# PSUM bank order of the attention phase, and the fill matmuls that prepare the output-projection banks

A Trainium2 kernel in Tile, reviewed for correctness before it was run.

## The reference

~~~python
import jax, jax.numpy as jnp
from jax import lax
import numpy as np
D_MODEL = 1024
BATCH = 1
SEQ = 1024
DEPTH = 1
CHUNK = 64
Q_BLOCK = 128
NORM_EPS = 1e-6
GDN_HEADS = 4
GDN_HEAD_DIM = 128
GDN_WIDTH = GDN_HEADS * GDN_HEAD_DIM
CONV_WIDTH = 4
MLA_HEADS = 8
MLA_NOPE_DIM = 64
MLA_ROPE_DIM = 32
MLA_V_DIM = 64
MLA_Q_RANK = 256
MLA_KV_RANK = 128
MLA_WIDTH = MLA_HEADS * MLA_V_DIM
ROPE_THETA = 10000.0
MIX_WIDTH = GDN_WIDTH + MLA_WIDTH
D_FF = 4 * D_MODEL
IN_SIZES = (GDN_WIDTH, GDN_WIDTH, GDN_WIDTH, GDN_WIDTH, GDN_HEADS, GDN_HEADS,
            MLA_Q_RANK, MLA_KV_RANK, MLA_ROPE_DIM)
IN_WIDTH = 4 * GDN_WIDTH + 2 * GDN_HEADS + MLA_Q_RANK + MLA_KV_RANK + MLA_ROPE_DIM
kernel_name = "hybrid_gdn_mla_sandwich_block"
def rms_norm(x, gain):
    xf = x.astype(jnp.float32)
    y = xf * lax.rsqrt(jnp.mean(xf * xf, axis=-1, keepdims=True) + NORM_EPS)
    return (y * gain.astype(jnp.float32)).astype(x.dtype)
def l2_norm(x):
    xf = x.astype(jnp.float32)
    return xf * lax.rsqrt(jnp.sum(xf * xf, axis=-1, keepdims=True) + NORM_EPS)
def causal_depthwise_conv(x, w):
    k = w.shape[0]
    return lax.conv_general_dilated(
        x, w[:, None, :].astype(x.dtype), window_strides=(1,), padding=[(k - 1, 0)],
        dimension_numbers=("NWC", "WIO", "NWC"), feature_group_count=x.shape[-1])
def rope_angles(positions):
    inv_freq = ROPE_THETA ** (-jnp.arange(0, MLA_ROPE_DIM, 2, dtype=jnp.float32) / MLA_ROPE_DIM)
    ang = positions.astype(jnp.float32)[..., None] * inv_freq
    return jnp.cos(ang), jnp.sin(ang)
def apply_rope(x, cos, sin):
    xf = x.astype(jnp.float32)
    x1, x2 = jnp.split(xf, 2, axis=-1)
    return jnp.concatenate([x1 * cos - x2 * sin, x2 * cos + x1 * sin], axis=-1).astype(x.dtype)
def gated_delta_rule(q, k, v, beta, log_a):
    b, s, h, dk = q.shape
    dv = v.shape[-1]
    n = s // CHUNK
    def chunks(t):
        t = t.reshape((b, n, CHUNK, h) + t.shape[3:])
        return jnp.moveaxis(t, 3, 1)
    q, k, v = chunks(q), chunks(k), chunks(v)
    beta, log_a = chunks(beta), chunks(log_a)
    g = jnp.cumsum(log_a, axis=-1)
    idx = jnp.arange(CHUNK)
    strict = idx[:, None] > idx[None, :]
    causal = idx[:, None] >= idx[None, :]
    gdiff = g[..., :, None] - g[..., None, :]
    decay_strict = jnp.exp(jnp.where(strict, gdiff, -jnp.inf))
    decay_causal = jnp.exp(jnp.where(causal, gdiff, -jnp.inf))
    k_beta = k * beta[..., None]
    a_mat = jnp.einsum("bhnid,bhnjd->bhnij", k_beta, k) * decay_strict
    eye = jnp.eye(CHUNK, dtype=jnp.float32)
    t_inv = lax.linalg.triangular_solve(eye + a_mat, jnp.broadcast_to(eye, a_mat.shape),
                                        left_side=True, lower=True)
    u = t_inv @ (v * beta[..., None])
    w = t_inv @ (k_beta * jnp.exp(g)[..., None])
    p = jnp.einsum("bhnid,bhnjd->bhnij", q, k) * decay_causal
    q_dec = q * jnp.exp(g)[..., None]
    g_last = g[..., -1]
    k_dec = k * jnp.exp(g_last[..., None] - g)[..., None]
    def step(state, xs):
        q_c, k_c, u_c, w_c, p_c, gl = xs
        v_new = u_c - jnp.einsum("bhcd,bhde->bhce", w_c, state)
        o = (jnp.einsum("bhcd,bhde->bhce", q_c, state)
             + jnp.einsum("bhij,bhje->bhie", p_c, v_new))
        state = state * jnp.exp(gl)[..., None, None] + jnp.einsum("bhcd,bhce->bhde", k_c, v_new)
        return state, o
    xs = tuple(jnp.moveaxis(t, 2, 0) for t in (q_dec, k_dec, u, w, p, g_last))
    state0 = jnp.zeros((b, h, dk, dv), jnp.float32)
    _, o = lax.scan(step, state0, xs)
    return jnp.transpose(o, (1, 0, 3, 2, 4)).reshape(b, s, h, dv)
def gated_deltanet_group(q, k, v, gate, a_logit, b_logit, conv_w, a_log, dt_bias, out_norm):
    bsz, s, _ = q.shape
    qkv = jax.nn.silu(causal_depthwise_conv(jnp.concatenate([q, k, v], axis=-1), conv_w))
    q, k, v = jnp.split(qkv, 3, axis=-1)
    q = l2_norm(q.reshape(bsz, s, GDN_HEADS, GDN_HEAD_DIM)) * (GDN_HEAD_DIM ** -0.5)
    k = l2_norm(k.reshape(bsz, s, GDN_HEADS, GDN_HEAD_DIM))
    v = v.reshape(bsz, s, GDN_HEADS, GDN_HEAD_DIM).astype(jnp.float32)
    beta = jax.nn.sigmoid(b_logit.astype(jnp.float32))
    log_a = -jnp.exp(a_log.astype(jnp.float32)) * jax.nn.softplus(
        a_logit.astype(jnp.float32) + dt_bias.astype(jnp.float32))
    o = gated_delta_rule(q, k, v, beta, log_a)
    g = jax.nn.silu(gate.astype(jnp.float32)).reshape(bsz, s, GDN_HEADS, GDN_HEAD_DIM)
    o = rms_norm(o, out_norm) * g
    return o.reshape(bsz, s, GDN_WIDTH).astype(gate.dtype)
def mla_group(c_q, c_kv, k_rope, cos, sin, q_norm, w_q_up, kv_norm, w_kv_up):
    b, s, _ = c_q.shape
    dqk = MLA_NOPE_DIM + MLA_ROPE_DIM
    q = (rms_norm(c_q, q_norm) @ w_q_up).reshape(b, s, MLA_HEADS, dqk)
    q_nope, q_rope = q[..., :MLA_NOPE_DIM], q[..., MLA_NOPE_DIM:]
    kv = (rms_norm(c_kv, kv_norm) @ w_kv_up).reshape(b, s, MLA_HEADS, MLA_NOPE_DIM + MLA_V_DIM)
    k_nope, v = kv[..., :MLA_NOPE_DIM], kv[..., MLA_NOPE_DIM:]
    q_rope = apply_rope(q_rope, cos[:, :, None, :], sin[:, :, None, :])
    k_rope = apply_rope(k_rope, cos, sin)
    q = jnp.concatenate([q_nope, q_rope], axis=-1)
    k = jnp.concatenate(
        [k_nope, jnp.broadcast_to(k_rope[:, :, None, :], (b, s, MLA_HEADS, MLA_ROPE_DIM))], axis=-1)
    scale = dqk ** -0.5
    n_blk = s // Q_BLOCK
    q_blocks = jnp.moveaxis(q.reshape(b, n_blk, Q_BLOCK, MLA_HEADS, dqk), 1, 0)
    key_chunk = jnp.arange(s) // CHUNK
    def attend(xs):
        q_b, blk = xs
        q_chunk = (blk * Q_BLOCK + jnp.arange(Q_BLOCK)) // CHUNK
        scores = jnp.einsum("bqhd,bkhd->bhqk", q_b, k,
                            preferred_element_type=jnp.float32) * scale
        mask = key_chunk[None, :] <= q_chunk[:, None]
        probs = jax.nn.softmax(jnp.where(mask, scores, -jnp.inf), axis=-1).astype(v.dtype)
        return jnp.einsum("bhqk,bkhd->bqhd", probs, v)
    o = lax.map(attend, (q_blocks, jnp.arange(n_blk)))
    return jnp.moveaxis(o, 0, 1).reshape(b, s, MLA_WIDTH)
def setup_inputs(seed: int = 0) -> dict:
    key = jax.random.key(seed)
    ks = jax.random.split(key, 20)
    f32 = jnp.float32
    def normal(k, shape, fan_in):
        return jax.random.normal(k, shape, f32) * (fan_in ** -0.5)
    def gain(k, shape):
        return 1.0 + 0.1 * jax.random.normal(k, shape, f32)
    x = jax.random.normal(ks[0], (BATCH, SEQ, D_MODEL), f32)
    offsets = jax.random.randint(ks[1], (BATCH, 1), 0, 4096)
    positions = (offsets + jnp.arange(SEQ)[None, :]).astype(jnp.int32)
    a_log = jnp.log(jax.random.uniform(ks[2], (DEPTH, GDN_HEADS), f32, 1.0, 16.0))
    dt = jnp.exp(jax.random.uniform(ks[3], (DEPTH, GDN_HEADS), f32,
                                    float(np.log(1e-3)), float(np.log(1e-1))))
    dt_bias = dt + jnp.log(-jnp.expm1(-dt))
    return {
        "x": x,
        "positions": positions,
        "mix_pre_norm": gain(ks[4], (DEPTH, D_MODEL)),
        "w_in": normal(ks[5], (DEPTH, D_MODEL, IN_WIDTH), D_MODEL),
        "conv_w": normal(ks[6], (DEPTH, CONV_WIDTH, 3 * GDN_WIDTH), CONV_WIDTH),
        "a_log": a_log,
        "dt_bias": dt_bias,
        "gdn_out_norm": gain(ks[7], (DEPTH, GDN_HEAD_DIM)),
        "q_norm": gain(ks[8], (DEPTH, MLA_Q_RANK)),
        "w_q_up": normal(ks[9], (DEPTH, MLA_Q_RANK, MLA_HEADS * (MLA_NOPE_DIM + MLA_ROPE_DIM)), MLA_Q_RANK),
        "kv_norm": gain(ks[10], (DEPTH, MLA_KV_RANK)),
        "w_kv_up": normal(ks[11], (DEPTH, MLA_KV_RANK, MLA_HEADS * (MLA_NOPE_DIM + MLA_V_DIM)), MLA_KV_RANK),
        "w_out": normal(ks[12], (DEPTH, MIX_WIDTH, D_MODEL), MIX_WIDTH),
        "mix_post_norm": gain(ks[13], (DEPTH, D_MODEL)),
        "ffn_pre_norm": gain(ks[14], (DEPTH, D_MODEL)),
        "w_up": normal(ks[15], (DEPTH, D_MODEL, D_FF), D_MODEL),
        "w_down": normal(ks[16], (DEPTH, D_FF, D_MODEL), D_FF),
        "ffn_post_norm": gain(ks[17], (DEPTH, D_MODEL)),
    }
def reference(x, positions, mix_pre_norm, w_in, conv_w, a_log, dt_bias, gdn_out_norm,
              q_norm, w_q_up, kv_norm, w_kv_up, w_out, mix_post_norm,
              ffn_pre_norm, w_up, w_down, ffn_post_norm):
    cos, sin = rope_angles(positions)
    offsets = [int(o) for o in np.cumsum(IN_SIZES)[:-1]]
    for l in range(DEPTH):
        h = rms_norm(x, mix_pre_norm[l])
        proj = h @ w_in[l]
        gq, gk, gv, gg, ga, gb, cq, ckv, kr = jnp.split(proj, offsets, axis=-1)
        o_gdn = gated_deltanet_group(gq, gk, gv, gg, ga, gb, conv_w[l], a_log[l],
                                     dt_bias[l], gdn_out_norm[l])
        o_mla = mla_group(cq, ckv, kr, cos, sin, q_norm[l], w_q_up[l], kv_norm[l], w_kv_up[l])
        mixed = jnp.concatenate([o_gdn.astype(x.dtype), o_mla.astype(x.dtype)], axis=-1) @ w_out[l]
        x = x + rms_norm(mixed, mix_post_norm[l])
        h = rms_norm(x, ffn_pre_norm[l])
        f = jnp.square(jax.nn.relu(h @ w_up[l])) @ w_down[l]
        x = x + rms_norm(f, ffn_post_norm[l])
    return x
_drawn_inputs = setup_inputs
def setup_inputs(seed=0):
    import zlib
    import numpy as np
    out = dict(_drawn_inputs(seed))
    spreads = {}
    factors = {'q_norm': 3.767}
    for name, (base, spread) in spreads.items():
        noise = np.random.default_rng([zlib.crc32(name.encode()), seed]).standard_normal(out[name].shape)
        drawn = base * np.exp(spread * noise) if base else spread * noise
        out[name] = __import__('jax').numpy.asarray(drawn.astype(out[name].dtype))
    for name, factor in factors.items():
        out[name] = (out[name] * factor).astype(out[name].dtype)
    return out
~~~

## The kernel before

This version passed the check below.

Parts that the change does not touch are left out, as marked.

~~~python
from contextlib import ExitStack
import numpy as np
import concourse.bass as bass
from concourse import mybir
from concourse.masks import make_identity
F32 = mybir.dt.float32
F32R = mybir.dt.float32r
I32 = mybir.dt.int32
AF = mybir.ActivationFunctionType
ALU = mybir.AluOpType
AX = mybir.AxisListType
PSUM = bass.MemoryType.PSUM
DRAM = bass.MemoryType.DRAM
P = 128
T = 1024
D = 1024
KT = D // P
NT = T // P
HALF = 512
EPS = 1e-6
GH = 4
DK = 128
MH = 8
NPAIR = MH // 2
ROPE = 32
DQK = 96
FF = 4096
NPR = FF // (2 * P)
NFILL = NPR // 2
NLAST = 424
NEG = -1.0e30
INV_FREQ = (np.float32(10000.0) ** (-np.arange(0, ROPE, 2, dtype=np.float32) / np.float32(ROPE))).astype(np.float32)
TWO_PI = (6.28125, 0.0019350051879882812, 3.0199158e-07)
C_QN, C_KVN, C_ON, C_ALOG, C_DT, C_CONV = 0, 2, 3, 4, 8, 12
NCOL = C_CONV + 48
NB = 9
class Weave:
# ... lines 38 to 49 left out
    def run(self, tasks):
        state = [[g, self.t] for g in tasks]
        while state:
# ... lines 53 to 76 left out
            if y is None:
                state.pop(i)
            else:
                state[i][1] = y if isinstance(y, str) or y[0] == "need" else self.t if lat is None else done
# ... lines 81 to 84 left out
def build(tc, a, out):
    nc = tc.nc
    mm = nc.tensor.matmul
    transpose = nc.tensor.transpose
    const_stack, right_stack, left_stack = ExitStack(), ExitStack(), ExitStack()
    def pool(stack, name, side="left", **kw):
        return stack.enter_context(tc.tile_pool(name=name, bufs=1, side=side, reuse_waits="tile", **kw))
    cp = pool(const_stack, "const")
    wp = pool(const_stack, "stream")
    pool(const_stack, "edge", side="right").tile([P, 120], F32, name="edge")
    ps_stack = ExitStack()
    pp = []
    def psum_pool(name, **bufs):
        ps_stack.close()
        pp[:] = [ps_stack.enter_context(tc.tile_pool(name=name, bufs=1, space=PSUM, reuse_waits="tile")), bufs]
        for tag in bufs:
            psum2("order") if tag == "ps2" else psum("order", tag)
    dp = const_stack.enter_context(tc.tile_pool(name="dram", bufs=1, space=DRAM))
    def psum(name, tag="ps"):
        return pp[0].tile([P, HALF], F32, name=name, tag=tag, bufs=pp[1][tag])
    def psum2(name):
        return pp[0].tile([P, 2, HALF], F32, name=name, tag="ps2", bufs=pp[1]["ps2"])
    cp.tile([P, 96], F32, name="edge_b")
    ident = cp.tile([P, P], F32, name="ident")
    make_identity(nc, ident)
    ones = cp.tile([P, P], F32, name="ones")
    nc.vector.memset(ones, 1.0)
    cols = cp.tile([P, NCOL], F32, name="cols")
    cp.tile([P, 32], F32, name="edge_c")
# ... lines 114 to 116 left out
    def small(shape, name, bufs=2):
        return cur[0].tile([P] + list(shape), F32, name=name, tag=name, bufs=bufs)
# ... lines 119 to 138 left out
    def after(later, earlier, why):
        dep = mybir.DependencyInfo(mybir.DependencyClass.NoSync, mybir.DependencyReason.DATA)
        tc.add_manual_dep(later, earlier.name, dep, reason=why)
# ... lines 142 to 146 left out
    def load_raw(src, width):
        raw = wp.tile([P, width], F32, name="raw", tag="raw", bufs=3)
        load_chained(raw, src)
        return raw
    def stream_pair(width):
        return tuple(wp.tile([P, width], F32R, name=x, tag=x, bufs=3) for x in ("whi", "wlo"))
# ... lines 153 to 160 left out
    def mm3(ps, lhs, rhs, start, stop, **kw):
        mm(ps, lhs[0], rhs[0], start=start, stop=False, **kw)
        mm(ps, lhs[0], rhs[1], start=False, stop=False, **kw)
        mm(ps, lhs[1], rhs[0], start=False, stop=stop, **kw)
    def cut(pair, *idx):
        return tuple(t[idx] for t in pair)
    def scratch(name, *shape):
        return dp.tile(list(shape), F32, name=name)
# ... lines 169 to 185 left out
    d_act = [scratch(f"d_act{u}", 7, P, D) for u in range(NPR // 2)]
    psum_pool("psA", ps=5, pj=3)
    R = ExitStack()
    rp = pool(R, "hT", side="right")
    L = ExitStack()
    cur[0] = lp = pool(L, "gdn")
    LB = ExitStack()
    lbp = pool(LB, "work")
    W = Weave({"a": 12, "b": NB})
    def atile(name, dt=F32):
        W.live["a"] += 1
        return lp.tile([P, T], dt, name=name, tag="a", bufs=12)
    def btile(name, dt=F32):
        W.live["b"] += 1
        return lbp.tile([P, T], dt, name=name, tag="b", bufs=NB)
    def free(tag, n=1):
        W.live[tag] -= n
    def half_tile(name):
        return lp.tile([P, HALF], F32, name=name, tag="hf", bufs=3)
# ... lines 205 to 208 left out
    upper = lp.tile([P, P], F32, name="upper")
    nc.gpsimd.affine_select(upper, ones, pattern=[[1, P]], compare_op=ALU.is_ge, fill=0.0, base=0, channel_multiplier=-1)
    neg = lp.tile([P, P], F32, name="neg")
    lp.tile([P, 56], F32, name="edge_w")
    nc.gpsimd.memset(neg, 0.0)
    nc.gpsimd.affine_select(neg, neg, pattern=[[1, P]], compare_op=ALU.is_ge, fill=NEG, base=0, channel_multiplier=-1)
    hT = [[tuple(rp.tile([P, 4, HALF], F32R, name=f"hT{x}{half}{i}") for x in ("hi", "lo")) for i in range(2)] for half in range(2)]
# ... lines 216 to 219 left out
    gab = lp.tile([P, NT, 8], F32, name="gab")
    lp.tile([P, 48], F32, name="edge_g")
# ... lines 222 to 226 left out
    for n in range(2):
        mm(gmix[n], ones[0:1, :], grow[:, n * HALF : (n + 1) * HALF], start=True, stop=True)
    wl_raw = []
    def load_last(i):
        raw = (wp if i < 3 else lbp).tile([P, 2 * NLAST], F32, name="raw", tag="raw" if i < 3 else "b", bufs=3 if i < 3 else NB)
# ... lines 232 to 320 left out
    def hb(name):
        return lp.tile(shp, F32, name=name)
    beta, loga, ealog = hb("beta"), hb("loga"), lp.tile([P, GH], F32, name="ealog")
    gcol, eg, egl, cdec, ssk, ck, nk, tq = (hb(n) for n in ("gcol", "eg", "egl", "cdec", "ssk", "ck", "nk", "tq"))
    W.live.update(a=4, b=5)
    def decays():
# ... lines 327 to 352 left out
        la = loga.rearrange("p h t -> p (h t)")
        mm(ps[:, 0:32], upper, la, start=True, stop=True)
        mm(ps[:, 32:64], ones, la, start=True, stop=True)
        g, gl = (ps[:, i : i + 32].rearrange("p (h t) -> p h t", h=GH) for i in (0, 32))
        nc.vector.tensor_copy(gcol, g)
# ... lines 358 to 372 left out
    NF = ROPE // 2
    posi = lp.tile([P, NT], I32, name="posi")
    nc.scalar.dma_start(posi, a["pos"])
    posf = lp.tile([P, NT], F32, name="posf")
    freq = lp.tile([P, NF], F32, name="freq")
    for f in range(NF):
        nc.gpsimd.memset(freq[:, f : f + 1], float(INV_FREQ[f]))
    cos = lp.tile([P, NT, NF], F32, name="cos")
    sin = lp.tile([P, NT, NF], F32, name="sin")
# ... lines 382 to 417 left out
    def queries(half, cq):
# ... lines 419 to 423 left out
        for j in range(4):
# ... lines 425 to 438 left out
            t1 = lp.tile(sh, F32, name="rope_t", tag="rope_t", bufs=2)
# ... lines 440 to 466 left out
    def keys_values():
# ... lines 468 to 476 left out
        for half in range(2):
            hs = slice(half * HALF, (half + 1) * HALF)
            for p in range(NPAIR):
                ps = psum("ps_up_k")
                mm3(ps, cut(w, slice(None), slice(p * P, (p + 1) * P)), cut(ckv, slice(None), hs), True, True)
                keep(ps, d_k[p * P : (p + 1) * P, hs], p % 2)
                yield step(0.65, 0.6 * (1 - p % 2), 0.6 * (p % 2), lat=None)
        for b in range(NT):
            ps = psum("ps_v")
            mm3(ps, cut(ckv, slice(None), slice(b * P, (b + 1) * P)), cut(w, slice(None), slice(HALF, T)), True, True)
            keep(ps, d_v[:, b].rearrange("p h c -> p (h c)"), b % 2)
            if b == NT - 1:
# ... lines 489 to 544 left out
    def head_k(h):
# ... lines 546 to 558 left out
        yield f"k{h}"
        _, kT = ys.pop(("k", h))
        nc.scalar.dma_start(d_kT[h], kT)
        ktok[h] = atile(f"ktok{h}")
        token_major(kT, ktok[h])
        kj = lp.tile([P, P], F32, name=f"kj{h}", tag="kj")
# ... lines 565 to 577 left out
        A = btile(f"A{h}")
        for b4 in range(2):
            ps = psum("ps_kk")
            for j in range(4):
                s = slice((4 * b4 + j) * P, (4 * b4 + j + 1) * P)
                mm(ps[:, j * P : (j + 1) * P], kT[:, s], kT[:, s], start=True, stop=True)
            for j in range(4):
                b = 4 * b4 + j
# ... lines 586 to 593 left out
    def head_q(h):
# ... lines 595 to 599 left out
        yield f"q{h}"
        sq, qT = ys.pop(("q", h))
        nc.scalar.activation(sq, qT, AF.Square)
        for b4 in range(2):
            ps = psum("ps_kq")
            hs = slice(4 * b4 * P, 4 * (b4 + 1) * P)
            for j in range(4):
                s = slice((4 * b4 + j) * P, (4 * b4 + j + 1) * P)
                mm(ps[:, j * P : (j + 1) * P], kT[:, s], qT[:, s], start=True, stop=True)
            nc.vector.tensor_tensor(PT[:, hs], ps, Es[h][:, hs], op=ALU.mult)
        nc.sync.dma_start(d_PT[h], PT)
        psq = psum("ps_q2")
        for b in range(NT):
            mm(psq[:, b : b + 1], sq[:, b * P : (b + 1) * P], ones[:, 0:1], start=True, stop=True)
        nc.vector.tensor_scalar(tq[:, h, :], psq[:, 0:NT], EPS, DK * EPS, op0=ALU.add, op1=ALU.mult)
        nc.gpsimd.tensor_tensor(er, er, qT, op=ALU.mult)
        nc.sync.dma_start(d_qd[h], er)
        Es.pop(h)
        free("b", 5)
        free("a")
        W.signal(f"q done {h}")
        yield step(1.8, 1.3, 1.1, 2.3)
    def head_v(h):
        yield f"v{h}"
        yield need("a", 1)
        _, vT = ys.pop(("v", h))
        vtok[h] = atile(f"vtok{h}")
        token_major(vT, vtok[h], nk[:, h, :])
# ... lines 628 to 630 left out
    def substitute():
        for h in range(GH):
            yield f"A{h}"
            if h == 0:
                yield need("a", 3)
                N, X, Y = atile("N"), atile("Xs"), atile("Ys")
# ... lines 637 to 664 left out
    def levels(h):
# ... lines 666 to 671 left out
        X, E, Y = (btile(f"{n}{h}") for n in ("X", "El", "Yl"))
# ... lines 673 to 686 left out
        def products(lhs, rhs, name):
            out_ps = []
            for half in range(2):
                ps = psum(name)
                for j in range(4):
                    b = slice((4 * half + j) * P, (4 * half + j + 1) * P)
                    mm(ps[:, j * P : (j + 1) * P], lhs[:, b], rhs[:, b], start=True, stop=True)
                out_ps.append(ps)
            return out_ps
# ... lines 696 to 729 left out
    def scan():
        for h in range(GH):
            yield f"Z{h}"
            yield f"v done {h}"
        psum_pool("psS", pq=4, po=2, ps=2)
        for c in range(NT + 2):
            s = slice(c * P, (c + 1) * P)
            if c < NT:
# ... lines 738 to 742 left out
                if c > 0:
                    for h in range(GH):
                        v, p1 = vtok[h][:, s], psum("ps_s1", "pq")[:, :P]
                        mm(p1, kb[:, h], state(h, c), start=True, stop=True)
                        nc.vector.scalar_tensor_tensor(v, p1, eg[:, h, c : c + 1], v, op0=ALU.mult, op1=ALU.add)
            if 1 <= c <= NT:
# ... lines 749 to 751 left out
            for h in range(GH if c < NT else 0):
                v, p2 = vtok[h][:, s], psum("ps_s2", "pq")[:, :P]
                mm(p2, Zt[h][:, s], v, start=True, stop=True)
                if c < NT - 1:
                    vd.append(lp.tile([P, P], F32, name="scan_vd", tag=f"scan_vd{h}"))
                    nc.scalar.activation(vd[h], p2, AF.Copy, scale=cdec[:, h, c : c + 1])
                nc.scalar.activation(v, p2, AF.Copy, scale=ck[:, h, c : c + 1])
            if 1 <= c <= NT:
                outputs(c - 1, (2, 3))
            if c < NT - 1:
                for h in range(GH):
                    p3 = psum("ps_s3", "pq")[:, :P]
                    mm(p3, ktok[h][:, s], vd[h], start=True, stop=True)
                    if c == 0:
                        nc.vector.tensor_copy(state(h, 1), p3)
                    else:
                        nc.vector.scalar_tensor_tensor(
                            state(h, c + 1), state(h, c), egl[:, h, c : c + 1], p3, op0=ALU.mult, op1=ALU.add
                        )
            if 1 <= c <= NT:
                out_norm(c - 1)
            if c >= 2:
                out_rows(c - 2)
                if c % 2:
                    free("b", 3)
            yield step(5.0, 4.0, 3.0, lat=None)
    def outputs(c, heads):
        _, pb, qb = block(c)
        for h in heads:
            hs = slice(h * P, (h + 1) * P)
            if c > 0:
                mm(psO[c][:, hs], qb[:, h], state(h, c), start=True, stop=False)
            mm(psO[c][:, hs], pb[:, h], vtok[h][:, c * P : (c + 1) * P], start=(c == 0), stop=True)
    nc.vector.tensor_scalar(col(C_ON, 0), col(C_ON, 0), 0.5, None, op0=ALU.mult)
    def out_norm(c):
        po, pb = psO[c], block(c)[1]
        so = small([GH], "so", bufs=4)
        oj = lp.tile([P, P], F32, name="oj", tag="oj", bufs=1)
        for h in range(GH):
            nc.scalar.activation(oj, po[:, h * P : (h + 1) * P], AF.Square, accum_out=so[:, h : h + 1])
        nc.vector.scalar_tensor_tensor(so, so, 1.0 / DK, tq[:, :, c], op0=ALU.mult, op1=ALU.add)
        ro = rsqrt(so, [GH], "ro")
        nc.vector.tensor_tensor(pb, blocks3(po), ro.unsqueeze(2).to_broadcast([P, GH, P]), op=ALU.mult)
    def out_rows(c):
        _, pb, qb = block(c)
        pt = psum("ps_onT")
        for h in range(GH):
            transpose(pt[:, h * P : (h + 1) * P], pb[:, h], ident)
        nc.scalar.activation(qb, blocks3(pt), AF.Copy, scale=col(C_ON, 0))
        nc.scalar.dma_start(d_go[:, :, c * P : (c + 1) * P].rearrange("h p i -> p h i"), qb)
    def pair_of(dst, src, lo):
        first = nc.scalar.copy(dst[0], src).ins
        lo.tensor_tensor(dst[1], src, dst[0].bitcast(F32), op=ALU.subtract)
        return first
    lat, kTm, qTm, V = [], [], [], {}
    def cpair(name):
        t = lat[0].tile([P, 2 * T], F32R, name=name, tag="c", bufs=4)
        return t[:, :T], t[:, T:]
    def vtile(name):
        return lat[0].tile([P, T], F32R, name=name, tag="V", bufs=2)
    def raw_tile():
        return wp.tile([P, T], F32, name="raw", tag="raw", bufs=3)
    asked_rows = {}
    def ask_head(h):
        asked_rows["k", h], asked_rows["q", h] = k, q = raw_tile(), raw_tile()
        load_chained(k[:64], d_k[64 * h : 64 * h + 64])
        if h < 2:
            load_chained(k[64:DQK], d_kr)
        load_chained(q[:64], d_q[64 * h : 64 * h + 64])
        load_chained(q[64:DQK], d_r[ROPE * h : ROPE * (h + 1)])
    def ask_values(h):
        asked_rows["v", h] = v = raw_tile()[:, :HALF].rearrange("p (b c) -> p b c", c=64)
        load_chained(v, d_v[:, :, h])
    def split_keys(h, lo):
        rows = slice(0, DQK if h < 2 else 64)
        return pair_of(cut(kTm[h % 2], rows), asked_rows.pop(("k", h))[rows], lo)
    def split_queries(h, lo):
        return pair_of(cut(qTm[h % 2], slice(0, DQK)), asked_rows.pop(("q", h))[:DQK], lo)
    def split_values(h, lo):
        v, e = asked_rows.pop(("v", h)), h % 2
        V[h] = vt = vtile(f"V{h}").rearrange("p (b c) -> p b c", c=P)
        return pair_of((vt[:, :, 64 * e : 64 * e + 64], vt[:, :, 64 - 64 * e : P - 64 * e]), v, lo)
    def filler():
        yield "v1"
        yield from keys_values()
    def latent_side():
        cq = yield from latents(0)
        yield from key_rope()
        for half in range(2):
            yield from queries(half, cq)
            if half == 0:
                cq = yield from latents(1)
    W.run(
        [decays()]
        + [head_k(h) for h in range(GH)]
        + [g for h in range(GH) for g in (head_q(h), head_v(h))]
        + [substitute()]
        + [levels(h) for h in range(GH)]
        + [scan_loads(), scan(), filler(), latent_side(), projections()]
    )
    LB.close()
    L.close()
    psum_pool("psB", ou=1, o=1, ps2=2, pt=2)
    first = pool(const_stack, "first")
    R1, R2, L = ExitStack(), ExitStack(), ExitStack()
    lat.append(pool(R1, "latent"))
    cur[0] = lp = pool(L, "mla")
    lp.tile([P, 32], F32, name="edge_m")
    mixT, gmix, part, mp = [None] * NPAIR, {}, [], []
    def spare_pair():
        return tuple(first.tile([P, T], F32R, name=x, tag=x) for x in ("first_hi", "first_lo"))
    mixT[0] = spare_pair()
    kTm[:] = [cpair(f"kT{e}") for e in range(2)]
    qTm[:] = [cpair(f"qT{e}") for e in range(2)]
    ask_head(0)
    split_keys(0, nc.vector)
    split_queries(0, nc.vector)
    ask_values(0)
    split_values(0, nc.vector)
    def mtile(name, dt=F32R):
        return mp[0].tile([P, T], dt, name=name, tag="m", bufs=16)
    probs, PT, po, oT = {}, {}, {}, {}
    softmaxed = []
    def scores(h, q):
        K, e = slice(0, DQK), h % 2
        n = (q + 1) * P
        npc = 1 if n <= HALF else 2
        w = n // npc
        ps = psum2("ps_sc")
        qs = slice(q * P, (q + 1) * P)
        for i in range(npc):
            mm3(ps[:, i, :w], cut(qTm[e], K, qs), cut(kTm[e], K, slice(i * w, (i + 1) * w)), True, True)
        nc.vector.memset(ps[0:64, npc - 1, w - 64 : w], NEG)
        nm, sm, rs = (small([1], n_, 4) for n_ in ("nm", "sm", "rs"))
        nc.vector.tensor_reduce(nm, ps[:, :npc, :w], axis=AX.XY, op=ALU.max, negate=True)
        Pt = lp.tile([P, T], F32, name="Pt", tag="Pt", bufs=4)
        e = nc.scalar.activation(
            Pt[:, :n].rearrange("p (i w) -> p i w", i=npc), ps[:, :npc, :w], AF.Exp, bias=nm, scale=1.0, accum_out=sm
        )
        softmaxed.append(e.ins)
        nc.vector.reciprocal(rs, sm)
        if q < 5:
            nc.gpsimd.tensor_tensor(Pt[:, :n], Pt[:, :n], rs.to_broadcast([P, n]), op=ALU.mult)
        else:
            nc.vector.tensor_scalar(Pt[:, :n], Pt[:, :n], rs, None, op0=ALU.mult)
        probs[h, q] = Pt
    def transposes(h, q):
        m, qi = divmod(q, 2)
        nb = 2 * m + 2
        if qi == 0:
            PT[h, m] = [
                tuple(lp.tile([P, 4, 256], F32R, name=f"PT{x}", tag=f"PT{x}", bufs=3) for x in ("hi", "lo"))
                for _ in range(0, nb, 4)
            ]
        Pt = probs.pop((h, q))
        for g, (hi, lo) in enumerate(PT[h, m]):
            n = min(4, q + 1 - 4 * g)
            if n <= 0:
                continue
            ps = psum("ps_PT", "pt")
            for j in range(n):
                b = 4 * g + j
                transpose(ps[:, j * P : (j + 1) * P], Pt[:, b * P : (b + 1) * P], ident)
            ps3 = ps[:, : n * P].rearrange("p (j q) -> p j q", q=P)
            cs = slice(qi * P, (qi + 1) * P)
            nc.scalar.copy(hi[:, :n, cs], ps3)
            nc.vector.tensor_sub(lo[:, :n, cs], ps3, hi[:, :n, cs].bitcast(F32))
    sides = [slice(0, 64), slice(64, 128)]
    def attend(h, m):
        p, e = divmod(h, 2)
        own, oth = sides[e], sides[1 - e]
        ps = psum("ps_o", "o")[:, :256]
        nb = 2 * m + 2
        pairs = PT.pop((h, m))
        for b in range(nb):
            hi, lo = cut(pairs[b // 4], slice(None), b % 4)
            cs = slice(P, 256) if b == nb - 1 else slice(0, 256)
            mm(ps[:, cs], V[h][:, b], hi[:, cs], start=(b == 0), stop=False)
            mm(ps[:, cs], V[h][:, b], lo[:, cs], start=False, stop=(b == nb - 1))
        hs = slice(256 * m, 256 * (m + 1))
        if p not in oT:
            oT[p] = lp.tile([P, T], F32, name=f"o{p}", tag="o")
        th = lp.tile([P, 256], F32, name="th", tag="th", bufs=2)
        nc.scalar.copy(th[own], ps[oth])
        nc.vector.tensor_tensor(oT[p][own, hs], ps[own], th[own], op=ALU.add)
        if e == 1:
            if not mixT[p]:
                mixT[p] = mtile(f"mixhi{p}"), mtile(f"mixlo{p}")
            pair_of(cut(mixT[p], slice(None), hs), oT[p][:, hs], nc.gpsimd)
    def gate(h, half):
        s = slice(half * HALF, (half + 1) * HALF)
        o = lp.tile([P, HALF], F32, name="go", tag="go", bufs=2)
        load_chained(o, d_go[h, :, s])
        ps = psum("ps_gate", "ou")
        for k in range(KT):
            mm3(ps, cut(w_gate[h], slice(None), slice(k * P, (k + 1) * P)), h_cols(half, k), k == 0, k == KT - 1)
            if k % 2 and k < KT - 1:
                yield
        g = lp.tile([P, HALF], F32, name="gate", tag="gate", bufs=2)
        nc.scalar.activation(g, ps, AF.Tanh, scale=0.5)
        nc.vector.scalar_tensor_tensor(g, g, 1.0, ps, op0=ALU.add, op1=ALU.mult)
        nc.gpsimd.tensor_tensor(g, g, o, op=ALU.mult)
        nc.scalar.dma_start(d_gate[h, :, s], g)
        yield
    def load_tokens(dst, src, j):
        load_chained(dst.rearrange("p (h t) -> p h t", h=GH), src[:, :, 256 * j : 256 * (j + 1)].rearrange("h p t -> p h t"))
    def load_gates(js, tile_of):
        for j in js:
            gs[j] = tile_of()
            load_tokens(gs[j], d_gate, j)
    gs = {}
    def gdn_pairs(js):
        for j in js:
            gmix[j] = mtile(f"ghi{j}"), mtile(f"glo{j}")
            pair_of(gmix[j], gs[j], nc.vector)
    def out_cols(w, i):
        return cut(w[i // 2], slice(None), slice((i % 2) * HALF, (i % 2 + 1) * HALF))
    def mix_pair():
        return mtile("whi4"), mtile("wlo4")
    def background():
        for h, half in ((0, 0), (0, 1), (1, 0), (1, 1), (2, 0), (3, 0)):
            yield from gate(h, half)
            if h < 2 and half == 0:
                w_gate.append(stream(a["w_qkvg"][14 + h]))
            if (h, half) == (1, 1):
                w = [[stream(a["w_out"][0, 0])], []]
        load_gates((0,), raw_tile)
        yield from gate(2, 1)
        w[0].append(stream(a["w_out"][0, 1]))
        yield from gate(3, 1)
        R.close()
        mp.append(pool(R2, "mix", side="right"))
        load_gates((1,), lambda: mtile("g", F32))
        gdn_pairs((0, 1))
        w[1] = [stream(a["w_out"][1, k], spare=mix_pair if k else None) for k in range(2)]
        yield
        for t in range(NT):
            if t == 0:
                load_gates((2, 3), lambda: mtile("g", F32))
            if t == 2:
                gdn_pairs((2, 3))
            part.append(None)
            for n in range(2):
                ps = psum("ps_out", "ou")
                for h in range(GH):
                    c = h * 256 + (t % 2) * P
                    mm3(ps, cut(gmix[t // 2], slice(None), slice(c, c + P)), out_cols(w[n], h), h == 0, h == GH - 1)
                    if h == 1:
                        yield
                if n == 0:
                    part[t] = mtile(f"part{t}", F32)
                nc.scalar.copy(part[t][:, n * HALF : (n + 1) * HALF], ps)
                yield
    def out_pairs(ps, t, n, pairs, onto=False):
        kw = dict(skip_group_check=True) if onto else {}
        for p in pairs:
            mm3(ps, cut(mixT[p], slice(None), slice(t * P, (t + 1) * P)), out_cols(w[n], p), p == 0 and not onto, p == NPAIR - 1, **kw)
    def out_add(ps, t, n, ss):
        h = part[t][:, n * HALF : (n + 1) * HALF]
        nc.vector.tensor_tensor(h, h, ps, op=ALU.add)
        nc.scalar.activation(ps, h, AF.Square, accum_out=ss[:, n : n + 1])
    early, ss1 = {}, {}
    def out_early(t):
        early[t] = psum2("ps_out")
        for n in range(2):
            out_pairs(early[t][:, n], t, n, range(NPAIR - 1))
    units = [(h, q) for h in range(MH) for q in (6, 7, 0, 1, 4, 5, 2, 3)]
    LAG = 2
    bg, emitted = background(), 0
    for i in range(len(units) + LAG + 1):
        while bg and emitted < (10 + i * 23 / 24 if i < 24 else 33 + (i - 24) * 32 / 33):
            if next(bg, 0) == 0:
                bg = None
            emitted += 1
        if i < len(units):
            h, q = units[i]
            scores(h, q)
            if h + 1 < MH:
                for n, f in ((1, ask_head), (4, ask_values)):
                    if i % NT == n:
                        f(h + 1)
                for n, f in ((2, split_keys), (3, split_queries), (5, split_values)):
                    if i % NT == n:
                        after(f(h + 1, nc.gpsimd), softmaxed[-1], "not ahead of the probabilities")
        if 0 <= i - LAG < len(units):
            transposes(*units[i - LAG])
        if i >= LAG + 1:
            h, q = units[i - LAG - 1]
            if q % 2:
                attend(h, q // 2)
        if i == 58:
            w = [[stream(a["w_out"][n, 2 + k], spare=mix_pair if n and k else None) for k in range(2)] for n in range(2)]
        if i - len(units) in (1, 2):
            out_early(i - len(units) - 1)
    for t in early:
        ss1[t] = cp.tile([P, 2], F32, name=f"ss1_{t}")
        for n in range(2):
            out_pairs(early[t][:, n], t, n, (NPAIR - 1,))
            out_add(early[t][:, n], t, n, ss1[t])
    L.close()
    psum_pool("psC", out=4, tr=2, ps=2)
    for _ in range(4):
        mm(psum("ps_out", "out"), w[0][0][0][:, :P], w[0][0][0][:, :HALF], start=True, stop=True)
    L = ExitStack()
    bp = pool(L, "blocks")
    gp = pool(L, "outp")
    def gtile(name, dt=F32):
        return gp.tile([P, D], dt, name=name, tag="g", bufs=6)
    cur[0] = gp
    gb = gtile("gpost")
    nc.scalar.dma_start(gb, a["mix_post"].partition_broadcast(P))
    gf = gtile("gffn")
    nc.scalar.dma_start(gf, a["ffn_pre"].partition_broadcast(P))
    def out_proj(t):
        h = part[t]
        xt = gtile("xt")
        nc.sync.dma_start(xt, a["x"][t * P : (t + 1) * P, :])
        if t not in early:
            ss1[t] = small([2], "ss1")
            banks = [psum("ps_out", "out") for n in range(2)]
            for n, ps in enumerate(banks):
                other = h[:, n * HALF : (n + 1) * HALF]
                nc.scalar.copy(ps, other)
                out_pairs(ps, t, n, range(NPAIR), onto=True)
                nc.scalar.activation(other, ps, AF.Square, accum_out=ss1[t][:, n : n + 1])
        else:
            banks = [h[:, :HALF], h[:, HALF:]]
        ss = ss1[t]
        nc.vector.tensor_scalar(ss[:, 0:1], ss[:, 0:1], ss[:, 1:2], None, op0=ALU.add)
        r = rstd_of(ss[:, 0:1], D, "rpost")
        for n, ps in enumerate(banks):
            s = slice(n * HALF, (n + 1) * HALF)
            nc.vector.scalar_tensor_tensor(h[:, s], ps, r, gb[:, s], op0=ALU.mult, op1=ALU.mult)
        nc.vector.tensor_add(xt, xt, h)
        nc.scalar.dma_start(d_x1[t], xt)
        ss2 = small([1], "ss2")
        nc.scalar.activation(h, xt, AF.Square, accum_out=ss2)
        r2 = rstd_of(ss2, D, "rffn")
        nc.vector.scalar_tensor_tensor(h, xt, r2, gf, op0=ALU.mult, op1=ALU.mult)
    def big(name, pl, tag):
        return [tuple(pl.tile([P, 4, HALF], F32R, name=f"{name}{x}", tag=tag, bufs=4) for x in ("hi", "lo"))]
    def halves_of(name, tile_of):
        return [tuple(tile_of(f"{name}{x}{i}", F32R).rearrange("p (k c) -> p k c", k=2) for x in ("hi", "lo")) for i in range(2)]
    def moving(block, k):
        n = 4 // len(block)
        return cut(block[k // n], slice(None), k % n)
    def put(block, src, c):
        ps = psum("ps_h2T", "tr")
        for j in range(4):
            transpose(ps[:, j * P : (j + 1) * P], src[:, j * P : (j + 1) * P], ident)
        n = 4 // len(block)
        for i, pair in enumerate(block):
            hi, lo = cut(pair, slice(None), slice(None), slice(c * P, (c + 1) * P))
            s = blocks3(ps[:, i * n * P : (i + 1) * n * P])
            nc.scalar.copy(hi, s)
            nc.vector.tensor_sub(lo, s, hi.bitcast(F32))
    first_half, second_half = slice(0, HALF), slice(HALF, D)
    B11, B21 = big("B11", lat[0], "c"), big("B21", lat[0], "c")
    later = {}
    def ffn_in(t):
        h = part[t]
        if t < 4:
            put(B11, h[:, first_half], t)
            put(B21, h[:, second_half], t)
            return
        if t == 4:
            later.update(T1=big("T1", bp, "b"), B22=big("B22", bp, "b"), T2=halves_of("T2", mtile))
        o, c = part[t - 4], t - 4
        t2 = gtile("t2")[:, :HALF]
        nc.vector.tensor_sub(o[:, first_half], h[:, first_half], o[:, first_half])
        put(later["T1"], o[:, first_half], c)
        yield
        nc.vector.tensor_sub(t2, h[:, second_half], o[:, first_half])
        put(later["T2"], t2, c)
        yield
        nc.vector.tensor_sub(o[:, second_half], o[:, second_half], t2)
        if t == 4:
            later.update(T4=halves_of("T4", mtile), T3=halves_of("T3", gtile))
        put(later["T4"], o[:, second_half], c)
        yield
        put(later["B22"], h[:, second_half], c)
        yield
        nc.vector.tensor_sub(h[:, first_half], h[:, second_half], h[:, first_half])
        put(later["T3"], h[:, first_half], c)
        part[t] = part[t - 4] = None
        yield
    ring, raws = [0], [0]
    def pair_tiles():
        ring[0] += 1
        n = ring[0] % 5
        return spare_pair() if n == 3 else (vtile("wv_hi"), vtile("wv_lo")) if n == 4 else stream_pair(D)
    def raw_of(src):
        raws[0] += 1
        r = gtile("raw") if raws[0] % 4 == 3 else raw_tile()
        load_chained(r, src)
        return r
    def split_of(raw, n=D, eng=None):
        hi, lo = pair_tiles()
        nc.scalar.copy(hi[:, :n], raw)
        (eng or nc.vector).tensor_tensor(lo[:, :n], raw, hi[:, :n].bitcast(F32), op=ALU.subtract)
        return hi, lo
    def k_slice(w, half, k):
        return cut(w, slice(None), slice(half * HALF + k * P, half * HALF + (k + 1) * P))
    def product(ps, w, half, block, more=False):
        for k in range(4):
            mm3(ps, k_slice(w, half, k), moving(block, k), k == 0 and not more, k == 3, skip_group_check=more)
    def square(x):
        nc.scalar.activation(x, x, AF.Relu)
        nc.scalar.activation(x, x, AF.Square)
    def early_pair(p):
        return p % 2 == 0
    def filler(p):
        m = p >= 8 and p % 4 == 0
        x = mtile(f"raw{p}", F32) if m else raw_of(a["w_up"][2 * p])
        if m:
            load_chained(x, a["w_up"][2 * p])
        w = split_of(x)
        yield
        ps = psum("ps_up")
        for k in range(4):
# ... lines 1172 to 1177 left out
        for k in range(4):
            mm3(ps, k_slice(w, 1, k), moving(B21, k), False, k == 3, skip_group_check=True)
            if k == 1:
                yield
# ... lines 1182 to 1202 left out
    def prepare(p):
        r1, r2 = loaded.pop(p)
        w = wts[p] = {}
        if not early_pair(p):
# ... lines 1207 to 1221 left out
    def up_pair(p, ahead):
        w, early_ = wts.pop(p), early_pair(p)
        c1, c2, s1, s2 = (mtile(f"{n}_{p}", F32) for n in ("c1", "c2", "s1", "s2"))
        a11 = s1[:, second_half] if early_ else c1[:, first_half]
# ... lines 1226 to 1246 left out
        if not early_:
            product(ps1, w["A1"], 1, B21, more=True)
            nc.scalar.activation(c1[:, first_half], ps1, AF.Relu)
            nc.scalar.activation(c1[:, first_half], c1[:, first_half], AF.Square)
        product(ps5, w["S4"], 0, later["B22"], more=True)
        nc.vector.tensor_tensor(c1[:, second_half], c1[:, second_half], ps5, op=ALU.add)
        square(c1[:, second_half])
# ... lines 1254 to 1270 left out
    for t in range(NT):
# ... lines 1272 to 1275 left out
        if t >= 6:
            run(fill)
            run(fill)
    psum_pool("psT", tr=4, ps=4)
    for t in range(4, NT):
        for _ in ffn_in(t):
# ... lines 1282 to 1288 left out
    for _ in ahead:
        pass
    psum_pool("psD", ps=8)
    cur[0] = cp
    NU = NPR // 2
# ... lines 1294 to 1300 left out
    def d_raw(src):
        draws[0] += 1
        r = raw_tile() if draws[0] % 11 < 3 else dp_pool[0].tile([P, D], F32, name="draw", tag="draw", bufs=8)
# ... lines 1304 to 1310 left out
    def kept(u):
        if u % 2 == 0:
            keep[u // 2] = lat[0].tile([P, 4, HALF], F32, name=f"keep{u}", tag="c", bufs=4)
# ... lines 1314 to 1348 left out
    L = ExitStack()
    ep = pool(L, "down")
    dp_pool.append(ep)
    gb2 = ep.tile([P, D], F32, name="gpost2")
    nc.scalar.dma_start(gb2, a["ffn_post"].partition_broadcast(P))
    R = [mtile(f"rows{t}", F32) for t in range(NT)]
# ... lines 1355 to 1360 left out
    def squares(t, lo_, hi_, k):
        if t not in ssf:
            ssf[t] = cp.tile([P, 2], F32, name="ssf", tag="ssf", bufs=NT)
        j = ep.tile([P, D], F32, name="junk", tag="junk", bufs=1)
# ... lines 1365 to 1368 left out
    def load_x1(t):
        x1[t] = ep.tile([P, D], F32, name="x1t", tag="x1t", bufs=4)
        nc.scalar.dma_start(x1[t], d_x1[t])
    def final(t, first=None):
        rows = R[t][:, first_half] if first is None else first, R[t][:, second_half]
        x1t = x1.pop(t)
        s1 = small([1], "ssr", 4)
        nc.vector.tensor_scalar(s1, ssf[t][:, 0:1], ssf[t][:, 1:2], None, op0=ALU.add)
# ... lines 1377 to 1414 left out
    LASTU = 3
    for n in range(2):
        d_prepare(n)
    for n, (i, u) in enumerate(steps):
# ... lines 1419 to 1432 left out
        for q in range(2):
            for t in range(4):
                mms(n, q, t, u == 0 and q == 0, u == NU - 1 and q == 1)
        dw.pop(n)
        if u == NU - 1:
            for t in range(4):
# ... lines 1439 to 1475 left out
def kernel(**inputs):
# ... lines 1477 to 1481 left out
    for name, v in layout(inputs).items():
        arrays[f"in_{name}_dram"] = v
        args[name] = nc.dram_tensor(f"in_{name}_dram", v.shape, mybir.dt.from_np(v.dtype), kind="ExternalInput").ap()
    o = nc.dram_tensor("out_0_dram", (T, D), F32, kind="ExternalOutput").ap()
    with _tile.TileContext(nc, schedule_with_timeline_sim=True) as tc:
        build(tc, args, o)
    r = _run(nc, [arrays], core_ids=[0])
    return r.results[0]["out_0_dram"].reshape(1, T, D)
~~~

## The change

The tags of the attention-phase PSUM pool are reordered so that the four banks later used by the output projection come from `ou`, `pt` and `o`. The two double banks that still hold the early output rows then lie under `tr` and `ps`. Three of the four dummy matmuls that set the written-bits of the `out` banks still run when `psC` opens. The fourth is held back until row block 3, just before its bank is needed, so the tensor engine starts the projection sooner.

~~~diff
--- before.py
+++ after.py
@@ -850,9 +850,9 @@
         + [scan_loads(), scan(), filler(), latent_side(), projections()]
     )
     LB.close()
     L.close()
-    psum_pool("psB", ou=1, o=1, ps2=2, pt=2)
+    psum_pool("psB", ou=1, pt=2, o=1, ps2=2)
     first = pool(const_stack, "first")
     R1, R2, L = ExitStack(), ExitStack(), ExitStack()
     lat.append(pool(R1, "latent"))
     cur[0] = lp = pool(L, "mla")
@@ -1049,10 +1049,13 @@
             out_pairs(early[t][:, n], t, n, (NPAIR - 1,))
             out_add(early[t][:, n], t, n, ss1[t])
     L.close()
     psum_pool("psC", out=4, tr=2, ps=2)
-    for _ in range(4):
-        mm(psum("ps_out", "out"), w[0][0][0][:, :P], w[0][0][0][:, :HALF], start=True, stop=True)
+    full = [psum("ps_out", "out") for _ in range(4)]
+    def fill_bank():
+        mm(full.pop(0), w[0][0][0][:, :P], w[0][0][0][:, :HALF], start=True, stop=True)
+    for _ in range(3):
+        fill_bank()
     L = ExitStack()
     bp = pool(L, "blocks")
     gp = pool(L, "outp")
     def gtile(name, dt=F32):
@@ -1067,8 +1070,10 @@
         xt = gtile("xt")
         nc.sync.dma_start(xt, a["x"][t * P : (t + 1) * P, :])
         if t not in early:
             ss1[t] = small([2], "ss1")
+            if t == 3:
+                fill_bank()
             banks = [psum("ps_out", "out") for n in range(2)]
             for n, ps in enumerate(banks):
                 other = h[:, n * HALF : (n + 1) * HALF]
                 nc.scalar.copy(ps, other)
~~~

## The check

The check is the build for the chip, then a run in the instruction-level simulator with its race detector on. The run must end, and the outputs must be finite and agree with the reference within bounds. The ways it can end:

A. it passes
B. a data race: two accesses to the same memory (SBUF, PSUM or DRAM) that nothing orders, a PSUM bank conflict among them
C. a semaphore race: a wait that different increments can meet, or an increment or clear that is not ordered with a wait and can change what the wait sees
D. deadlock or hang: instructions wait on each other for ever, whether the build finds the cycle, the simulator stops, or the run times out
E. NaN or inf turns up in an output or on the way
F. wrong values: finite, but they differ from the reference by more than the check allows
G. a read of memory that was never written or still holds another tile's data, or an access out of bounds
H. the build refuses the kernel: no space, an operand or instruction that the hardware rules do not allow, or a check of the builder such as low-precision accumulation
I. the chip stops the program with an error

## The review, before the run

**What the fills are for.** For `t >= 2`, `out_proj` seeds a bank with `nc.scalar.copy(ps, other)`. It then runs `out_pairs(ps, t, n, range(NPAIR), onto=True)`, in which every matmul has `start=False`. As the Trainium skill's page "PSUM — Partial Sum Buffer" states, a ScalarE write does not touch the written-bits. A matmul without the first flag adds only where the bit is set and overwrites where it is clear. Each `out` bank therefore needs all 512 columns marked before its first seed. `skip_group_check=True` removes the group check for these matmuls.

**Bank map.**
- Before: `ou` 0, `o` 1, `ps2` 2-5, `pt` 6-7.
- After: `ou` 0, `pt` 1-2, `o` 3, `ps2` 4-7.
- `psC`, both versions: `out` 0-3, `tr` 4-5, `ps` 6-7.

**Slots of `out`, the least trusted place.** `full = [psum("ps_out", "out") for _ in range(4)]` reserves nothing, because a tile takes its slot at its first write. The order of first writes is now full0, full1, full2, t2 bank 0, t2 bank 1, full3, t3 bank 0, t3 bank 1.

With four slots handed out in turn:
- full0, full1 and full2 take banks 0, 1 and 2.
- The first tile of `t == 2` takes bank 3, which nothing has filled.
- The second tile of `t == 2` takes bank 0.
- full3 takes bank 1, which is already filled.

The old loop wrote all four fills before any seed, so each bank was covered.

**Bits in bank 3 at that moment.** Its last user is `o`. `attend` takes `psum("ps_o", "o")[:, :256]`, and its first matmul has `start=(b == 0)`. That clears the whole bank's bits on all four quadrants, and the group marks only columns 0-255. Columns 256-511 stay clear.

For `t == 2`, `n == 0`, the first matmul of `mm3` therefore adds in columns 0-255. In columns 256-511 it overwrites the copied `part[2]`. The GDN half of `mixed` is lost for 128 tokens by 256 columns, and the row statistic `ss1` is wrong too. The later matmuls add normally, so the result is finite. The loss passes through the norm, `x1` and the FFN, and is far above rounding. After that pass bank 3 is fully marked, so later blocks come out right.

The old tag order would have hidden this, since bank 3 then belonged to `ps2`. Its last use there was an early output tile with 512 columns written in each bank.

**Checked and found safe.**
- Rows 0 and 1 are in `early`. They finish in `ps2` and take no `out` tile.
- `tr` and `ps` now lie over the early banks. Tile waits order them behind `out_add`, and the visible new groups there begin with a start.
- `w[0][0][0]` is still alive at `t == 3`, because `out_pairs` uses the same `w` for every row block.
- The `psB` sizes still total 1+2+1+4 = 8 banks.
- Fill matmul and seed copy on one bank are ordered by tile release, so no race or bank collision is seen.
- Four slots against at most two live tiles plus one fill leave no cycle of waits.
- No unwritten bytes are read: the copy covers all 512 columns, and the matmul also writes them.

**Remaining doubt.** If the allocator preferred the lowest released bank, `t == 2` could land on banks 0 and 1. The four consecutive fills of the passing version fit a rotating choice better.

A 11%, B 2%, C 1%, D 3%, E 1%, F 78%, G 2%, H 2%, I 0%.

Forecast: F

## The result

The version gave wrong values.

~~~text
output 0 (1, 1024, 1024): relative error 1.156e-01 (under 2e-2 is asked for); farthest at (0, 280, 416): 0.9589066505432129 for -2.617891788482666
~~~

## Why

**The fault.** Two lines of the change meet: the tag order `psum_pool("psB", ou=1, pt=2, o=1, ps2=2)`, and the deferral of the last fill to `if t == 3: fill_bank()`. Together they let the first seeded bank of row block 2 be used while half of its columns carry no written-bit.

**Slots.** `full = [psum("ps_out", "out") for _ in range(4)]` only names tiles. A slot is taken at the first write, in the order of the writes within the tag. Rows 0 and 1 are in `early` and take no `out` tile. With four slots used in turn:

- the three fills take banks 0, 1 and 2;
- `t == 2`, `n == 0` takes bank 3;
- `t == 2`, `n == 1` takes bank 0;
- the fill at `t == 3` takes bank 1, which was already filled;
- the two tiles of `t == 3` take banks that are already marked.

The deferred fill is a tile with its own turn, so it does not go to the bank that lacks one.

**The bits of bank 3.** In the new order `ou` is bank 0, `pt` banks 1-2, `o` bank 3 and `ps2` banks 4-7. `attend` uses `psum("ps_o", "o")[:, :256]` with `start=(b == 0)`. Each group clears the bits of the whole bank and sets only columns 0-255 again, so columns 256-511 are left clear.

**The loss.** In `out_proj`, `nc.scalar.copy(ps, other)` writes the partial sum from the GDN heads but sets no bits. `out_pairs(..., onto=True)` has no matmul with a start. Its first matmul adds in columns 0-255 and overwrites in columns 256-511, where the seed is lost. Later matmuls add. `ss1` is taken from the damaged bank, so the norm factor of those rows is wrong as well. Nothing is uninitialised and nothing races, so the only symptom is a finite wrong value.

**The message fits.** The farthest element is `(0, 280, 416)`. Row 280 is 2 × 128 + 24, so it is in row block 2. Column 416 is in the `n == 0` half and within 256-511. That is the one rectangle the count predicts.

**Repair.** No repair is shown. The smallest one is to change `if t == 3:` to `if t == 2:` (not run). The fourth fill then takes bank 3 before any seed, and the tiles of `t == 2` and `t == 3` take banks 0, 1, 2 and 3, all marked. Putting back `for _ in range(4)` ahead of the loop and dropping the late call has the same effect (not run). Both cure the cause.

Restoring the old tag order alone would probably also pass (not run). `o` would be bank 1, which the second fill covers. Bank 3 would be left by an early output tile that wrote all its columns. That would leave the missing fill in place and rely on leftover bits.

The helper `fill_bank` as such, and `psum_pool("psC", out=4, tr=2, ps=2)`, which is unchanged, are not at fault in themselves.

**Not settled.** The calls to `out_proj` are in left-out lines, so their order is taken from the location of the error. Only the farthest element is printed, so the extent of the damage is inferred. No bank assignment is printed either.

## On a chip

Yes, it would do the same harm, silently. The Trainium skill's page "PSUM — Partial Sum Buffer" states, as measured on trn2, that a first matmul clears the bits of the whole bank on its quadrants, that ScalarE writes do not set them, and that wrong accumulation raises no error. This rests on that page and the code; no chip run is shown.

## The review in hindsight

The review was right, and the location in the message matches its rectangle of 128 tokens by 256 columns. Two steps decided it. It counted first writes instead of `tile()` calls: "`full = [...]` reserves nothing, because a tile takes its slot at its first write". It then asked what the last user of the unfilled bank had left, and found `[:, :256]` in `attend`.

Its remaining doubt was an allocator that prefers the lowest released bank, and it answered this in one sentence without working it through. The passing version could have been worked through. Had every fill been released at once and landed on bank 0, `t == 2` would have used banks 0 and 1. Bank 1 then belonged to `o`, with its upper 256 columns unmarked, so that version should have failed by the same mechanism. This argument removes only that form of the doubt: an allocator that prefers the lowest released bank, but whose four fills took banks 0 to 3 before any was released, would also fit the passing version. It would have justified a little more weight on F before the run.

## What to carry to other kernels

When PSUM is seeded by ScalarE or VectorE and then accumulated without a start, list for every bank which matmul last cleared and set its bits, and over which columns and quadrants, before the first seed. A change to the order of pool tags or to the moment of a fill can change that list, even if no matmul in the accumulation is touched. Count slots by first writes: a fill moved later takes a later turn and may mark a different bank from the one that needs it.
